# A change to a kernel

A Trainium2 kernel in Tile. Each change is traced through the code before it is run; then its result is given, and at the end why.

## The inputs

From the reference program:

~~~python
D_MODEL = 1024
BATCH = 1
SEQ = 1024
DEPTH = 1
CHUNK = 64
N_META = 16
Q_BLOCK = 128
D_MIX = D_MODEL
FOX_HEADS = 8
FOX_HEAD_DIM = 64
FOX_WIDTH = FOX_HEADS * FOX_HEAD_DIM
HG_HEADS = 4
HG_EXPAND = 128
HG_HEAD_V = (D_MIX - FOX_WIDTH) // HG_HEADS
HG_K = HG_HEADS * HG_EXPAND
HG_V = HG_HEADS * HG_HEAD_V
D_FF = -(-8 * D_MODEL // (3 * 256)) * 256
EPS = 1e-6
MASK_VALUE = -1e30
LOG_F_MIN = -30.0
IN_SIZES = (FOX_WIDTH, FOX_WIDTH, FOX_WIDTH, FOX_HEADS, HG_K, HG_K, HG_V, HG_V)
IN_COLS = sum(IN_SIZES)
kernel_name = "hymba_fox_hgrn2_hybrid_trunk"
_drawn_inputs = setup_inputs
def setup_inputs(seed: int = 0) -> dict:
    key = jax.random.key(seed)
    ks = jax.random.split(key, 14)
    nrm = lambda k, shape, s: jax.random.normal(k, shape, jnp.float32) * s
    return {
        "x": nrm(ks[0], (BATCH, SEQ, D_MODEL), 1.0),
        "meta": nrm(ks[1], (N_META, D_MODEL), 1.0),
        "norm_mix_w": 1.0 + nrm(ks[2], (DEPTH, D_MODEL), 0.02),
        "w_in": nrm(ks[3], (DEPTH, D_MODEL, IN_COLS), D_MODEL ** -0.5),
        "fox_f_bias": 2.0 + nrm(ks[4], (DEPTH, FOX_HEADS), 0.5),
        "hgrn_lb_raw": nrm(ks[5], (DEPTH, HG_K), 1.0),
        "hgrn_norm_w": 1.0 + nrm(ks[6], (DEPTH, HG_HEAD_V), 0.02),
        "w_out": nrm(ks[7], (DEPTH, D_MIX, D_MODEL), D_MIX ** -0.5),
        "norm_ffn_w": 1.0 + nrm(ks[8], (DEPTH, D_MODEL), 0.02),
        "w_ffn_gate": nrm(ks[9], (DEPTH, D_MODEL, D_FF), D_MODEL ** -0.5),
        "w_ffn_up": nrm(ks[10], (DEPTH, D_MODEL, D_FF), D_MODEL ** -0.5),
        "w_ffn_down": nrm(ks[11], (DEPTH, D_FF, D_MODEL), D_FF ** -0.5),
        "norm_final_w": 1.0 + nrm(ks[12], (D_MODEL,), 0.02),
    }
def setup_inputs(seed=0):
    import zlib
    import numpy as np
    out = dict(_drawn_inputs(seed))
    spreads = {}
    factors = {'meta': 3.198,
     'norm_mix_w': 3.728,
     'hgrn_norm_w': 6.38,
     'norm_ffn_w': 12.284,
     'norm_final_w': 8.34}
    for name, (base, spread) in spreads.items():
        noise = np.random.default_rng([zlib.crc32(name.encode()), seed]).standard_normal(out[name].shape)
        drawn = base * np.exp(spread * noise) if base else spread * noise
        out[name] = __import__('jax').numpy.asarray(drawn.astype(out[name].dtype))
    for name, factor in factors.items():
        out[name] = (out[name] * factor).astype(out[name].dtype)
    return out
~~~

## The kernel

This version passes the check below.

~~~python
from contextlib import ExitStack
import concourse.bass as bass
import concourse.tile as tile
from concourse import mybir
from concourse._compat import with_exitstack
from concourse.masks import make_identity
F32 = mybir.dt.float32
F32R = mybir.dt.float32r
I32 = mybir.dt.int32
AF = mybir.ActivationFunctionType
ALU = mybir.AluOpType
AX = mybir.AxisListType
PSUM = bass.MemoryType.PSUM
DRAM = bass.MemoryType.DRAM
P = 128
D = 1024
KT = D // P
META = 16
SEQ = 1024
L = META + SEQ
NT = SEQ // P
HEADS = 8
HD = 64
HGH = 4
DFF = 2816
FT = DFF // P
EPS = 1e-6
BIG = 1e30
ECLAMP = 2.0 ** 60
HF_MIN = -41.0
PRIO = 4000
LOG_F_MIN = -30.0
C_FQ, C_FK, C_FV, C_FF, C_HQ, C_HF, C_HI, C_HG = 0, 512, 1024, 1536, 1544, 2056, 2568, 3080
def f32(ap):
    return ap.bitcast(F32)
@with_exitstack
def hybrid_trunk(
    ctx: ExitStack,
    tc: tile.TileContext,
    x: bass.AP,
    meta: bass.AP,
    norm_mix_w: bass.AP,
    w_in: bass.AP,
    fox_f_bias: bass.AP,
    hgrn_lb_raw: bass.AP,
    hgrn_norm_w: bass.AP,
    w_out: bass.AP,
    norm_ffn_w: bass.AP,
    w_ffn_gate: bass.AP,
    w_ffn_up: bass.AP,
    w_ffn_down: bass.AP,
    norm_final_w: bass.AP,
    out: bass.AP,
):
    nc = tc.nc
    vec, act, pool, pe, sync = nc.vector, nc.scalar, nc.gpsimd, nc.tensor, nc.sync
    act.preload_act_table_set("natural_log_exp_and_others")
    dram = ctx.enter_context(tc.tile_pool(name="dram", bufs=1, space=DRAM))
    v_dram = dram.tile([NT + 1, P, HEADS, P], F32, name="v_dram")
    hv_dram = dram.tile([NT + 1, P, HGH * P], F32, name="hv_dram")
    nl_dram = dram.tile([HEADS, L], F32, name="nl_dram")
    mix_dram = dram.tile([KT, P, SEQ], F32, name="mix_dram")
    hT_dram = dram.tile([FT, P, SEQ], F32, name="hT_dram")
    h_dram = dram.tile([NT, P, D], F32, name="h_dram")
    left = lambda name, bufs=1: tc.tile_pool(name=name, bufs=bufs, side="left")
    right = lambda name, bufs=1: tc.tile_pool(name=name, bufs=bufs, side="right")
    const = ctx.enter_context(left("const"))
    ident = const.tile([P, P], F32, name="ident")
    make_identity(nc, ident)
    def keep(t, pattern, base, cm):
        pool.affine_select(out=t, in_=t, pattern=pattern, compare_op=ALU.is_ge, fill=0.0, base=base, channel_multiplier=cm)
    mbase = const.tile([P, P], F32, name="mbase")
    pool.memset(mbase, 1.0)
    mb3 = mbase.rearrange("p (a b) -> p a b", b=4)
    keep(mb3, [[4, 32], [1, 4]], 0, -1)
    keep(mb3, [[-4, 32], [0, 4]], 0, 1)
    mlev = {}
    for lev in (4, 8, 16):
        m = const.tile([P, 256], F32, name=f"mlev{lev}")
        pool.memset(m, 1.0)
        m4 = m.rearrange("p (c a b) -> p c a b", c=4, b=lev)
        keep(m4, [[0, 4], [-2 * lev, 64 // lev], [0, lev]], 0, 1)
        keep(m4, [[0, 4], [2 * lev, 64 // lev], [0, lev]], lev - 1, -1)
        mlev[lev] = m.bitcast(I32).rearrange("p (a b) -> p a b", b=lev)
    zero = const.tile([P, P], F32, name="zero")
    pool.memset(zero, 0.0)
    reset4 = const.tile([P, 512], F32, name="reset4")
    pool.memset(reset4, 1.0)
    pool.memset(reset4.rearrange("p (a b) -> p a b", b=4)[:, :, 0:1], 0.0)
    fbias = const.tile([P, HEADS], F32, name="fbias")
    sync.dma_start(out=fbias, in_=fox_f_bias[0, :].partition_broadcast(P))
    lbraw = const.tile([P, HGH], F32, name="lbraw")
    sync.dma_start(out=lbraw, in_=hgrn_lb_raw[0, :].rearrange("(h p) -> p h", p=P))
    hnw = const.tile([P, 1], F32, name="hnw")
    sync.dma_start(out=hnw, in_=hgrn_norm_w[0, :].rearrange("(p o) -> p o", o=1))
    lbe = const.tile([P, HGH], F32, name="lbe")
    vec.tensor_sub(lbe, lbraw, lbraw)
    act.activation(lbe, lbe, AF.Exp)
    lbs = const.tile([P, HGH], F32, name="lbs")
    vec.reciprocal(lbs, lbe)
    vec.tensor_mul(lbs, lbs, lbe)
    lb = const.tile([P, HGH], F32, name="lb")
    vec.tensor_sub(lb, lbs, lbs)
    omlb = const.tile([P, HGH], F32, name="omlb")
    vec.tensor_scalar(omlb, lb, -1.0, 1.0, ALU.mult, ALU.add)
    lnomlb = const.tile([P, HGH], F32, name="lnomlb")
    act.activation(lnomlb, omlb, AF.Ln)
    small = ctx.enter_context(left("small", 4))
    def rstd(ss, n, rows, width):
        v = small.tile([P, 8], F32, name="rs_v", tag="rs_v")[:rows, :width]
        y = small.tile([P, 8], F32, name="rs_y", tag="rs_y")[:rows, :width]
        t = small.tile([P, 8], F32, name="rs_t", tag="rs_t")[:rows, :width]
        vec.tensor_scalar(v, ss, 1.0 / n, EPS, ALU.mult, ALU.add)
        act.activation(y, v, AF.Ln)
        act.activation(y, y, AF.Exp, scale=-0.5)
        vec.tensor_mul(t, y, y)
        vec.tensor_mul(t, t, v)
        vec.tensor_scalar(t, t, -0.5, 1.5, ALU.mult, ALU.add)
        vec.tensor_mul(y, y, t)
        return y
    w1 = ctx.enter_context(left("w1", 2))
    uT_pool = left("uT")
    uT = uT_pool.__enter__()
    u = (uT.tile([P, KT, L], F32R, name="u_hi"), uT.tile([P, KT, L], F32R, name="u_lo"))
    ps_pool = tc.tile_pool(name="ps", bufs=2, space=PSUM)
    ps = ps_pool.__enter__()
    def bank(tag, bufs=None):
        return ps.tile([P, 512], F32, name=tag, tag=tag, **({"bufs": bufs} if bufs else {}))
    dense = lambda: bank("dense", 3)
    def split(hi, lo, src, hi_engine=None):
        if hi_engine is pool:
            pool.tensor_scalar(hi, src, 1.0, 0.0, ALU.mult, ALU.add)
        else:
            act.copy(hi, src)
        vec.tensor_sub(lo, src, f32(hi))
    def norm_transpose(u, xt, rows, wb, xn_pool, col):
        xn = xn_pool.tile([P, D], F32, name="xn", tag="xn")
        junk = xn
        ss = small.tile([P, 1], F32, name="ss", tag="ss")
        act.activation(junk[:rows], xt[:rows], AF.Square, accum_out=ss[:rows])
        r = rstd(ss[:rows], D, rows, 1)
        vec.scalar_tensor_tensor(xn[:rows], xt[:rows], r, wb[:rows], ALU.mult, ALU.mult)
        for g in range(2):
            pt = bank("tr")
            p3 = pt.rearrange("p (k t) -> p k t", t=P)
            for k in range(4):
                pe.transpose(p3[:, k, :rows], xn[:rows, (4 * g + k) * P:(4 * g + k + 1) * P], ident[:rows, :rows])
            hi = u[0][:, 4 * g:4 * g + 4, col:col + rows]
            act.copy(hi, p3[:, :, :rows])
            vec.tensor_sub(u[1][:, 4 * g:4 * g + 4, col:col + rows], p3[:, :, :rows], f32(hi))
    def load_m(c0, wsrc):
        st = w1.tile([P, KT, P], F32, name="w_st", tag="w_st")
        sync.dma_start(out=st, in_=wsrc.rearrange("(k p) c -> p k c", p=P)[:, :, c0:c0 + P])
        hi = w1.tile([P, KT, P], F32R, name="w_hi", tag="w_hi")
        lo = w1.tile([P, KT, P], F32R, name="w_lo", tag="w_lo")
        split(hi, lo, st)
        return hi, lo
    def after(ins, other):
        tc.add_manual_dep(ins.ins, other.ins.name,
                          mybir.DependencyInfo(mybir.DependencyClass.NoSync, mybir.DependencyReason.DATA), reason="order")
    def mm3(o, ah, al, bh, bl, first=True, last=True, skip=False):
        pe.matmul(o, lhsT=ah, rhs=bh, start=first, stop=False, skip_group_check=skip)
        pe.matmul(o, lhsT=ah, rhs=bl, start=False, stop=False, skip_group_check=skip)
        pe.matmul(o, lhsT=al, rhs=bh, start=False, stop=last, skip_group_check=skip)
    def form1(u, w, c0, n):
        o = dense()
        hi, lo = w
        for k in range(KT):
            mm3(o[:, :n], hi[:, k, :], lo[:, k, :], u[0][:, k, c0:c0 + n], u[1][:, k, c0:c0 + n], k == 0, k == KT - 1)
        return o[:, :n]
    FULL = ((0, 348), (348, 346), (694, 346))
    REAL = ((META, 512), (META + 512, 512))
    def load_w2(pool_, c0, n, name):
        res = []
        for j in range(4):
            st = w1.tile([P, 2, n], F32, name="w_st", tag="w_st")
            sync.dma_start(out=st, in_=w_in[0, j * 256:(j + 1) * 256, c0:c0 + n].rearrange("(k p) c -> p k c", p=P))
            hi = pool_.tile([P, 2, n], F32R, name=f"{name}h{j}", bufs=1)
            lo = pool_.tile([P, 2, n], F32R, name=f"{name}l{j}", bufs=1)
            split(hi, lo, st)
            res.append((hi, lo))
        return res
    def form2(w, col, c0, n):
        o = dense()
        for k in range(KT):
            wh, wl = w[k // 2]
            mm3(o[:, :n], u[0][:, k, col:col + P], u[1][:, k, col:col + P],
                wh[:, k % 2, c0:c0 + n], wl[:, k % 2, c0:c0 + n], k == 0, k == KT - 1)
        return o
    TILES = [(0, P, META), (NT, META, 0)] + [(t, P, META + t * P) for t in range(1, NT)]
    with right("w2h") as w2h, right("norm", 2) as npool:
        wb = npool.tile([P, D], F32, name="wb", bufs=1)
        whi = None
        for slot, rows, col in TILES:
            xt = npool.tile([P, D], F32, name="xt", tag="xt", bufs=3)
            sync.dma_start(out=xt[:rows], in_=meta if slot == NT else x[0, slot * P:(slot + 1) * P, :])
            if whi is None:
                sync.dma_start(out=wb, in_=norm_mix_w[0, :].partition_broadcast(P))
                whi = load_w2(w2h, C_HI, 512, "whi")
            norm_transpose(u, xt, rows, wb, npool, col)
            o = form2(whi, col, 0, 512)
            hvt = npool.tile([P, HGH * P], F32, name="hvt", tag="hvt")
            act.copy(hvt[:rows], o[:rows])
            sync.dma_start(out=hv_dram[slot, :rows], in_=hvt[:rows])
    fv_pool = left("fv", 2)
    fv = fv_pool.__enter__()
    hg_pool = right("hg", 2)
    hg = hg_pool.__enter__()
    def fox_v(wv, z, tiles):
        for slot, rows, col in tiles:
            oa = form2(wv, col, 0, 256)
            ob = form2(wv, col, 256, 264)
            vt = fv.tile([P, HEADS, P], F32R, name="vt", tag="vt")
            for g, o in ((0, oa), (1, ob)):
                src = o[:rows, 0:256].rearrange("p (h d) -> p h d", d=HD)
                act.copy(vt[:rows, 4 * g:4 * g + 4, 0:HD], src)
                vec.tensor_sub(vt[:rows, 4 * g:4 * g + 4, HD:P], src, f32(vt[:rows, 4 * g:4 * g + 4, 0:HD]))
            sync.dma_start(out=v_dram[slot, :rows], in_=f32(vt[:rows]))
            vec.tensor_add(z[:rows, slot, :], ob[:rows, 256:264], fbias[:rows])
    def fox_gates(z):
        az = fv.tile([P, NT + 1, HEADS], F32, name="az", bufs=1)
        act.activation(az, z, AF.Abs)
        act.activation(az, az, AF.Exp, scale=-1.0)
        act.activation(az, az, AF.Ln, bias=1.0)
        vec.tensor_scalar(z, z, 0.0, None, ALU.min)
        vec.tensor_sub(z, z, az)
        nlT = fv.tile([HEADS, L], F32, name="nlT", tag="vt")
        for (dst, slots) in ((0, (NT,)), (META, (0, 1, 2, 3)), (META + 512, (4, 5, 6, 7))):
            pt = bank("tr")
            rows = META if slots[0] == NT else P
            for j, s in enumerate(slots):
                pe.transpose(pt[:HEADS, j * P:j * P + rows], z[:rows, s, :], ident[:rows, :rows])
            act.copy(nlT[:, dst:dst + rows * len(slots)], pt[:HEADS, :rows * len(slots)])
        resetg = fv.tile([HEADS, L], F32, name="resetg", tag="vt")
        pool.memset(resetg, 1.0)
        for g in range(1, 4):
            pool.memset(resetg[:, META + 256 * g:META + 256 * g + 1], 0.0)
        vec.tensor_tensor_scan(nlT, resetg, nlT, 0.0, ALU.mult, ALU.add)
        sync.dma_start(out=nl_dram, in_=nlT)
    def hgrn_proj(h):
        g = hg.tile([P, L], F32, name="hg_g", tag="hg_g")
        nk = hg.tile([P, L], F32, name="hg_n", tag="hg_n")
        w = load_m(C_HF + h * P, w_in[0])
        for c0, n in FULL:
            o = form1(u, w, c0, n)
            xs = hg.tile([P, 512], F32, name="gx", tag="gx", bufs=1)[:, :n]
            e = hg.tile([P, 512], F32, name="ge", tag="ge")[:, :n]
            l = hg.tile([P, 512], F32, name="gs", tag="gs")[:, :n]
            gc = g[:, c0:c0 + n]
            vec.tensor_scalar(xs, o, HF_MIN, None, ALU.max)
            act.activation(e, xs, AF.Exp, scale=-1.0)
            act.activation(l, e, AF.Ln, bias=1.0)
            act.activation(gc, e, AF.Ln, bias=1.0, scale=lb[:, h:h + 1])
            vec.tensor_sub(gc, gc, l)
            vec.tensor_scalar(gc, gc, LOG_F_MIN, None, ALU.max)
            vec.scalar_tensor_tensor(nk[:, c0:c0 + n], xs, lnomlb[:, h:h + 1], l, ALU.subtract, ALU.add)
        qs, sgs = [], []
        for (c, sc, tag, lst) in ((C_HQ, float(P) ** -0.5, "hg_q", qs), (C_HG, 1.0, "hg_s", sgs)):
            w = load_m(c + h * P, w_in[0])
            for c0, n in REAL:
                o = form1(u, w, c0, n)
                e = hg.tile([P, 512], F32, name="ge", tag="ge")
                s = hg.tile([P, 512], F32, name="gs", tag="gs")
                act.activation(e, o, AF.Exp, scale=-1.0)
                pool.tensor_scalar(e, e, ECLAMP, 0.0, ALU.min, ALU.max)
                act.activation(s, e, AF.Ln, bias=1.0)
                act.activation(s, s, AF.Exp, scale=-1.0)
                q = hg.tile([P, 512], F32, name=tag, tag=tag)
                vec.scalar_tensor_tensor(q, o, sc, s, ALU.mult, ALU.mult)
                lst.append(q)
        return g, nk, qs, sgs
    def hgrn_compute(h, g, nk, qs, sgs):
        hv = hg.tile([P, NT + 1, P], F32, name="hv", tag="hv", bufs=1)
        sync.dma_start(out=hv[:, :NT, :], in_=hv_dram[:NT, :, h * P:(h + 1) * P].rearrange("t p c -> p t c"))
        sync.dma_start(out=hv[:META, NT, :], in_=hv_dram[NT, :META, h * P:(h + 1) * P])
        pm = hg.tile([P, META], F32, name="pm", tag="pm")
        vec.tensor_tensor_scan(pm, reset4[:, 1:2].to_broadcast([P, META]), g[:, :META], 0.0, ALU.mult, ALU.add)
        kdm = hg.tile([P, META], F32, name="kdm", tag="kdm")
        vec.tensor_add(kdm, pm, nk[:, :META])
        act.activation(kdm, kdm, AF.Exp, scale=-1.0, bias=pm[:, META - 1:META])
        pt = bank("tr")
        pe.transpose(pt[:META, :P], kdm, ident)
        kdmT = hg.tile([META, P], F32, name="kdmT", tag="kdmT", bufs=1)
        act.copy(kdmT, pt[:META, :P])
        pt = bank("tr")
        pe.matmul(pt[:, :P], lhsT=kdmT, rhs=hv[:META, NT, :], start=True, stop=True)
        S = hg.tile([P, P], F32, name="S", tag="S", bufs=3)
        act.copy(S, pt[:, :P])
        for un in range(2):
            col = META + 512 * un
            gu, nu, q = g[:, col:col + 512], nk[:, col:col + 512], qs[un]
            AT = hg.tile([P, 4, P], F32, name="AT", tag="AT")
            pool.memset(AT, 0.0)
            Pt = hg.tile([P, 512], F32, name="hP", tag="hP")
            vec.tensor_tensor_scan(Pt, reset4, gu, 0.0, ALU.mult, ALU.add)
            R = hg.tile([P, 512], F32, name="hR", tag="hR")
            E = hg.tile([P, 512], F32, name="hE", tag="hE")
            X = hg.tile([P, 512], F32, name="hX", tag="hX", bufs=3)
            Y = hg.tile([P, 512], F32, name="hY", tag="hY", bufs=1)
            P3 = Pt.rearrange("p (a b) -> p a b", b=4)
            E3 = E.rearrange("p (a b) -> p a b", b=4)
            R3 = R.rearrange("p (a b) -> p a b", b=4)
            vec.tensor_sub(E3, P3, P3[:, :, 1:2].to_broadcast([P, 128, 4]))
            vec.tensor_add(R, nu, E)
            act.activation(X, E, AF.Exp)
            act.activation(Y, R, AF.Exp, scale=-1.0)
            vec.tensor_sub(R3, R3, E3[:, :, 3:4].to_broadcast([P, 128, 4]))
            vec.tensor_mul(X, X, q)
            gb = bank("g")
            for c in range(4):
                pe.matmul(gb[:, c * P:(c + 1) * P], lhsT=Y[:, c * P:(c + 1) * P], rhs=X[:, c * P:(c + 1) * P], start=True, stop=True)
            vec.copy_predicated(AT, mbase.bitcast(I32).unsqueeze(1).to_broadcast([P, 4, P]), gb.rearrange("p (c t) -> p c t", t=P))
            def gram(lev, X, late):
                gb = bank("g")
                for c in range(4):
                    r = X[:, c * P:(c + 1) * P].rearrange("p (a s b) -> p a s b", s=2, b=lev)[:, :, 1, :]
                    m = pe.matmul(gb[:, c * 64:(c + 1) * 64], lhsT=X[:, c * P:(c + 1) * P], rhs=r, start=True, stop=True)
                    if c == 0:
                        after(m, late)
                g3 = gb[:, :256].rearrange("p (c t) -> p c t", t=64)
                if lev <= 16:
                    a = AT.rearrange("p c (a s b) -> p (c a) s b", s=2, b=lev)[:, :, 1, :]
                    vec.copy_predicated(a, mlev[lev], gb[:, :256].rearrange("p (a b) -> p a b", b=lev))
                elif lev == 32:
                    act.copy(AT[0:32, :, 32:64], g3[0:32, :, 0:32])
                    act.copy(AT[64:96, :, 96:128], g3[64:96, :, 32:64])
                else:
                    act.copy(AT[0:64, :, 64:128], g3[0:64, :, :])
            pending = None
            for lev in (4, 8, 16, 32, 64):
                nb = 256 // lev
                P4 = Pt.rearrange("p (a s b) -> p a s b", s=2, b=lev)
                R4 = R.rearrange("p (a s b) -> p a s b", s=2, b=lev)
                q4 = q.rearrange("p (a s b) -> p a s b", s=2, b=lev)
                X = hg.tile([P, 512], F32, name="hX", tag="hX", bufs=3)
                X4 = X.rearrange("p (a s b) -> p a s b", s=2, b=lev)
                act.activation(X4[:, :, 0, :], R4[:, :, 0, :], AF.Exp, scale=-1.0)
                act.activation(X4[:, :, 1, :], P4[:, :, 1, :], AF.Exp)
                vec.tensor_sub(R4[:, :, 0, :], R4[:, :, 0, :], P4[:, :, 1, lev - 1:lev].to_broadcast([P, nb, lev]))
                vec.tensor_add(P4[:, :, 1, :], P4[:, :, 1, :], P4[:, :, 0, lev - 1:lev].to_broadcast([P, nb, lev]))
                late = vec.tensor_mul(X4[:, :, 1, :], X4[:, :, 1, :], q4[:, :, 1, :])
                if pending is not None:
                    gram(*pending, late)
                pending = (lev, X)
            kd = hg.tile([P, 512], F32, name="hX", tag="hX", bufs=3)
            act.activation(kd, R, AF.Exp, scale=-1.0)
            act.activation(Pt, Pt, AF.Exp)
            qd = hg.tile([P, 512], F32, name="hY", tag="hY", bufs=1)
            late = vec.tensor_mul(qd, Pt, q)
            gram(*pending, late)
            pt = bank("tr")
            for c in range(4):
                pe.transpose(pt[:, c * P:(c + 1) * P], kd[:, c * P:(c + 1) * P], ident)
            kdT = hg.tile([P, 512], F32, name="hE", tag="hE")
            act.copy(kdT, pt)
            sb = bank("tr")
            for c in range(4):
                pe.matmul(sb[:, c * P:(c + 1) * P], lhsT=kdT[:, c * P:(c + 1) * P], rhs=hv[:, 4 * un + c, :], start=True, stop=True)
            ob = bank("o", 1)
            for c in range(4):
                oc = ob[:, c * P:(c + 1) * P]
                pe.matmul(oc, lhsT=AT[:, c, :], rhs=hv[:, 4 * un + c, :], start=True, stop=False)
                pe.matmul(oc, lhsT=qd[:, c * P:(c + 1) * P], rhs=S, start=False, stop=True)
                Sn = hg.tile([P, P], F32, name="S", tag="S", bufs=3)
                vec.scalar_tensor_tensor(Sn, S, Pt[:, c * P + P - 1:c * P + P], sb[:, c * P:(c + 1) * P], ALU.mult, ALU.add)
                S = Sn
            y = hg.tile([P, 512], F32, name="hE", tag="hE")
            ss = small.tile([P, 4], F32, name="oss", tag="oss")
            for c in range(4):
                act.activation(y[:, c * P:(c + 1) * P], ob[:, c * P:(c + 1) * P], AF.Square, accum_out=ss[:, c:c + 1])
            r = rstd(ss, P, P, 4)
            for c in range(4):
                act.activation(y[:, c * P:(c + 1) * P], ob[:, c * P:(c + 1) * P], AF.Copy, scale=r[:, c:c + 1])
            pt = bank("tr")
            for c in range(4):
                pe.transpose(pt[:, c * P:(c + 1) * P], y[:, c * P:(c + 1) * P], ident)
            zt = hg.tile([P, 512], F32, name="hX", tag="hX", bufs=3)
            vec.scalar_tensor_tensor(zt, pt, hnw[:, 0:1], sgs[un], ALU.mult, ALU.mult)
            sync.dma_start(out=mix_dram[4 + h, :, 512 * un:512 * un + 512], in_=zt)
    def fox_proj(p):
        KS = [fx.tile([P, L], F32R, name=f"KS{j}", tag=f"KS{j}") for j in range(2)]
        QA = [fx.tile([P, SEQ], F32R, name=f"QA{j}", tag=f"QA{j}") for j in range(2)]
        w = load_m(C_FK + p * P, w_in[0])
        for c0, n in FULL:
            o = form1(u, w, c0, n)
            for j in range(2):
                a, b = (slice(0, 64), slice(64, 128)) if j == 0 else (slice(64, 128), slice(0, 64))
                act.copy(KS[j][a, c0:c0 + n], o[a])
                vec.tensor_sub(KS[j][b, c0:c0 + n], o[a], f32(KS[j][a, c0:c0 + n]))
        w = load_m(C_FQ + p * P, w_in[0])
        for c0, n in REAL:
            o = form1(u, w, c0, n)
            q0 = c0 - META
            for j in range(2):
                a, b = (slice(0, 64), slice(64, 128)) if j == 0 else (slice(64, 128), slice(0, 64))
                act.activation(QA[j][a, q0:q0 + n], o[a], AF.Copy, scale=-0.125)
                vec.scalar_tensor_tensor(QA[j][b, q0:q0 + n], o[a], -0.125, f32(QA[j][a, q0:q0 + n]), ALU.mult, ALU.subtract)
        return KS, QA
    def fox_head_load(p, j):
        h = 2 * p + j
        vt = fx.tile([P, NT + 1, P], F32R, name=f"v{j}", tag=f"v{j}", bufs=1)
        sync.dma_start(out=f32(vt[:, :NT, :]), in_=v_dram[:NT, :, h, :].rearrange("t p c -> p t c"))
        sync.dma_start(out=f32(vt[:META, NT, :]), in_=v_dram[NT, :META, h, :])
        nl = fx.tile([P, L], F32, name=f"nl{j}", tag=f"nl{j}", bufs=1)
        sync.dma_start(out=nl, in_=nl_dram[h, :].partition_broadcast(P))
        tg = fx.tile([P, 4], F32, name=f"tg{j}", tag=f"tg{j}", bufs=2)
        vec.tensor_scalar(tg[:, 0:4], nl[:, META + 255::256], -1.0, None, ALU.mult)
        return vt, nl, tg
    CHUNKS = {144: (256,), 272: (272,), 400: (400,), 528: (264, 264), 656: (328, 328), 784: (392, 392), 912: (456, 456), 1040: (348, 346, 346)}
    def fox_group(p, j, g, KS, QA, vt, nl, tg, mixp):
        QB = fx.tile([P, 256], F32R, name="QB", tag="QB")
        qc = 256 * g
        sync.dma_start(out=f32(QB[0:64]), in_=f32(QA[64:128, qc:qc + 256]))
        sync.dma_start(out=f32(QB[64:128]), in_=f32(QA[0:64, qc:qc + 256]))
        rs = small.tile([P, 2], F32, name="rs", tag="rs")
        Ss = []
        for ii in range(2):
            i = 2 * g + ii
            n = META + P * (i + 1)
            dm = fx.tile([P, P], F32, name="dm", tag="dm")
            pool.affine_select(out=dm, in_=nl[:, n - P:n], pattern=[[-1, P]], compare_op=ALU.is_ge, fill=BIG, base=0, channel_multiplier=1)
            S = fx.tile([P, L], F32, name="S_", tag="S_", bufs=3)
            mx = small.tile([P, 4], F32, name="mx", tag="mx")
            c0, prev, m = 0, 3e38, 0
            for w in CHUNKS[n]:
                sc = bank("g")
                pe.matmul(sc[:, :w], lhsT=QA[:, P * i:P * (i + 1)], rhs=KS[:, c0:c0 + w], start=True, stop=False)
                pe.matmul(sc[:, :w], lhsT=QB[:, P * ii:P * (ii + 1)], rhs=KS[:, c0:c0 + w], start=False, stop=True)
                e = min(c0 + w, n - P)
                for a, b, bias in ((c0, e, nl[:, c0:e]), (n - P, n, dm)):
                    if b > c0 + w:
                        continue
                    vec.tensor_tensor_reduce(out=S[:, a:b], in0=sc[:, a - c0:b - c0], in1=bias, scale=1.0, scalar=prev,
                                             op0=ALU.add, op1=ALU.min, accum_out=mx[:, m:m + 1])
                    prev = mx[:, m:m + 1]
                    m += 1
                c0 += w
            act.activation(S[:, :n], S[:, :n], AF.Exp, scale=-1.0, bias=prev, accum_out=rs[:, ii:ii + 1])
            Ss.append(S)
        rr = small.tile([P, 2], F32, name="rr", tag="rr")
        vec.reciprocal(rr, rs)
        ob = bank("o", 1)
        def pv(tag, rows, nb, cols, blk):
            pt = bank("tr")
            for b in range(nb):
                for ii in range(2):
                    o = pt[:rows, b * 256 + ii * P:b * 256 + (ii + 1) * P]
                    c = cols + b * P
                    src = zero if c >= META + (2 * g + ii + 1) * P else Ss[ii][:, c:c + rows]
                    pe.transpose(o, src, ident)
            w = nb * 256
            PH = fx.tile([rows, w], F32R, name=tag + "H", tag=tag + "H", bufs=3 if rows == P else 1)
            PL = fx.tile([rows, w], F32R, name=tag + "L", tag=tag + "L", bufs=3 if rows == P else 1)
            act.copy(PH, pt[:rows, :w])
            return PH, PL, rows, nb, blk, vec.tensor_sub(PL, pt[:rows, :w], f32(PH))
        def pv_mm(PH, PL, rows, nb, blk, _, late):
            for b in range(nb):
                v = vt[:rows, blk + b, :]
                m = pe.matmul(ob[:, :256], lhsT=v, rhs=PH[:, b * 256:(b + 1) * 256], start=blk == NT, stop=False)
                if b == 0 and late is not None:
                    after(m, late)
                pe.matmul(ob[:, :256], lhsT=v, rhs=PL[:, b * 256:(b + 1) * 256], start=False, stop=blk + b == 2 * g + 1)
        pend = pv("M", META, 1, 0, NT)
        for b in range(g + 1):
            nxt = pv("P", P, 2, META + 2 * b * P, 2 * b)
            pv_mm(*pend, nxt[-1])
            pend = nxt
        pv_mm(*pend, None)
        rb = bank("tr")
        for ii in range(2):
            pe.transpose(rb[:HD, ii * P:(ii + 1) * P], rr[:, ii:ii + 1].to_broadcast([P, HD]), ident)
        t = fx.tile([HD, 256], F32, name="ot", tag="ot", bufs=1)
        act.copy(t, ob[HD:P, :256])
        vec.tensor_add(t, t, ob[0:HD, :256])
        vec.tensor_mul(mixp[j * HD:(j + 1) * HD], t, rb[:HD, :256])
        if g < 3:
            w = META + 256 * (g + 1)
            pool.tensor_scalar(nl[:, :w], nl[:, :w], 1.0, tg[:, g:g + 1], ALU.mult, ALU.add)
    def fox_compute(p, KS, QA):
        heads = [fox_head_load(p, j) for j in range(2)]
        for g in range(4):
            mixp = fx.tile([P, 256], F32, name="mixp", tag="mixp")
            for j in range(2):
                fox_group(p, j, g, KS[j], QA[j], *heads[j], mixp)
            sync.dma_start(out=mix_dram[p, :, 256 * g:256 * (g + 1)], in_=mixp)
    a = hgrn_proj(0)
    wv = load_w2(fv, C_FV, 520, "wv")
    z = fv.tile([P, NT + 1, HEADS], F32, name="z", bufs=1)
    vec.memset(z[:, NT, :], 0.0)
    for s in range(4):
        hgrn_compute(s, *a)
        if s < 3:
            a = hgrn_proj(s + 1)
        fox_v(wv, z, TILES[2 * s:2 * s + 2 if s < 3 else 9])
    fox_gates(z)
    fv_pool.__exit__(None, None, None)
    hg_pool.__exit__(None, None, None)
    fx_pool = right("fx", 2)
    fx = fx_pool.__enter__()
    for s in range(3):
        b = fox_proj(s)
        fox_compute(s, *b)
    b = fox_proj(3)
    uT_pool.__exit__(None, None, None)
    op_pool, wo_pool = left("op", 2), left("wo")
    op, wo = op_pool.__enter__(), wo_pool.__enter__()
    wos = []
    for k in range(KT):
        st = w1.tile([P, D], F32, name="w_st", tag="w_st")
        sync.dma_start(out=st, in_=w_out[0, k * P:(k + 1) * P, :])
        hi = wo.tile([P, D], F32R, name=f"woh{k}")
        lo = wo.tile([P, D], F32R, name=f"wol{k}")
        split(hi, lo, st)
        wos.append((hi, lo))
    fox_compute(3, *b)
    for t in range(NT):
        ts_ = slice(t * P, (t + 1) * P)
        mt = op.tile([P, KT, P], F32, name="mt", tag="mt", bufs=1)
        mh = op.tile([P, KT, P], F32R, name="mh", tag="mh", bufs=1)
        ml = op.tile([P, KT, P], F32R, name="ml", tag="ml", bufs=1)
        for a, b in ((4, 8), (0, 3), (3, 4)):
            sync.dma_start(out=mt[:, a:b, :], in_=mix_dram[a:b, :, ts_].rearrange("k p c -> p k c"))
            split(mh[:, a:b, :], ml[:, a:b, :], mt[:, a:b, :])
        ht = op.tile([P, D], F32, name="ht", tag="ht")
        sync.dma_start(out=ht, in_=x[0, ts_, :])
        os_ = (dense(), dense())
        order = (4, 5, 6, 7, 0, 1, 2, 3)
        for ks in (order[:7], order[7:]):
            for half in range(2):
                hs = slice(512 * half, 512 * half + 512)
                for k in ks:
                    mm3(os_[half], mh[:, k, :], ml[:, k, :], wos[k][0][:, hs], wos[k][1][:, hs], k == 4, k == 3)
        for half in range(2):
            hs = slice(512 * half, 512 * half + 512)
            vec.tensor_add(ht[:, hs], ht[:, hs], os_[half])
        sync.dma_start(out=h_dram[t], in_=ht)
    fx_pool.__exit__(None, None, None)
    blocks = {}
    def block(pool_, name):
        blocks[name] = (pool_.tile([P, 4, 512], F32R, name=f"{name}_hi"), pool_.tile([P, 4, 512], F32R, name=f"{name}_lo"))
    def put(name, t, src):
        c = slice(t * P, (t + 1) * P)
        split(blocks[name][0][:, :, c], blocks[name][1][:, :, c], src)
    u2a_pool = right("u2a")
    u2a = u2a_pool.__enter__()
    for name in ("B11", "B21", "B22"):
        block(u2a, name)
    wb2 = op.tile([P, D], F32, name="wb2", bufs=1)
    sync.dma_start(out=wb2, in_=norm_ffn_w[0, :].partition_broadcast(P))
    def norm2(t):
        ht = op.tile([P, D], F32, name="h2", tag="ht")
        sync.dma_start(out=ht, in_=h_dram[t])
        xn = op.tile([P, D], F32, name="xn", tag="xn", bufs=1)
        ss = small.tile([P, 1], F32, name="ss", tag="ss")
        act.activation(xn, ht, AF.Square, accum_out=ss)
        r = rstd(ss, D, P, 1)
        vec.scalar_tensor_tensor(xn, ht, r, wb2, ALU.mult, ALU.mult)
        s = op.tile([P, KT, P], F32, name="sT", tag="mt", bufs=1)
        for g in range(2):
            pt = bank("tr")
            for k in range(4):
                pe.transpose(pt[:, k * P:(k + 1) * P], xn[:, (4 * g + k) * P:(4 * g + k + 1) * P], ident)
            act.copy(s[:, 4 * g:4 * g + 4, :], pt.rearrange("p (k t) -> p k t", t=P))
        return s
    for t in range(4):
        s0 = norm2(t)
        put("B11", t, s0[:, :4, :])
        put("B21", t, s0[:, 4:, :])
    wo_pool.__exit__(None, None, None)
    u2b_pool = right("u2b")
    u2b = u2b_pool.__enter__()
    for name in ("T2", "T3", "T1", "T4"):
        block(u2b, name)
    for t in range(4):
        c = slice(t * P, (t + 1) * P)
        s1 = norm2(t + 4)
        b12, b22 = s1[:, :4, :], s1[:, 4:, :]
        put("B22", t, b22)
        ta = op.tile([P, KT, P], F32, name="ta", tag="mh", bufs=1)
        t1, t2 = ta[:, :4, :], ta[:, 4:, :]
        vec.tensor_sub(t1, b12, f32(blocks["B11"][0][:, :, c]))
        vec.tensor_sub(t1, t1, f32(blocks["B11"][1][:, :, c]))
        vec.tensor_sub(t2, b22, t1)
        put("T2", t, t2)
        vec.tensor_sub(b12, b22, b12)
        put("T3", t, b12)
        put("T1", t, t1)
        vec.tensor_sub(t2, t2, f32(blocks["B21"][0][:, :, c]))
        vec.tensor_sub(t2, t2, f32(blocks["B21"][1][:, :, c]))
        put("T4", t, t2)
    op_pool.__exit__(None, None, None)
    ps_pool.__exit__(None, None, None)
    ps2 = ctx.enter_context(tc.tile_pool(name="ps2", bufs=8, space=PSUM))
    fw = ctx.enter_context(left("fw", 2))
    def bank2():
        return ps2.tile([P, 512], F32, name="pb", tag="pb")
    def tmp(tag, dtype=F32, bufs=2):
        return fw.tile([P, 512], dtype, name=tag, tag=tag, bufs=bufs)
    def split_tmp(src):
        hi, lo = tmp("bh", F32R, 8), tmp("bl", F32R, 8)
        split(hi, lo, src)
        return [(hi[:, k * P:(k + 1) * P], lo[:, k * P:(k + 1) * P]) for k in range(4)]
    def product(o, a, name, first_, last, skip=False):
        bh, bl = blocks[name]
        for k in range(4):
            mm3(o, a[k][0], a[k][1], bh[:, k, :], bl[:, k, :], first_ and k == 0, last and k == 3, skip)
    for m in range(FT):
        sts = []
        for wsrc in (w_ffn_gate, w_ffn_up):
            st = w1.tile([P, KT, P], F32, name="w_st", tag="w_st")
            sync.dma_start(out=st, in_=wsrc[0].rearrange("(k p) c -> p k c", p=P)[:, :, m * P:(m + 1) * P])
            sts.append(st)
        gt, ut = sts
        hi = w1.tile([P, KT, P], F32R, name="w_hi", tag="w_hi")
        lo = w1.tile([P, KT, P], F32R, name="w_lo", tag="w_lo")
        split(hi, lo, gt)
        A1 = [(hi[:, k, :], lo[:, k, :]) for k in range(KT)]
        flat = lambda t, j: t[:, 4 * j:4 * j + 4, :].rearrange("p k c -> p (k c)")
        A11, A12, A21, A22 = flat(gt, 0), flat(gt, 1), flat(ut, 0), flat(ut, 1)
        S1, S2, S3, S4 = (tmp("sS", F32, 5) for _ in range(4))
        vec.tensor_add(S1, A21, A22)
        vec.tensor_sub(S2, S1, A11)
        vec.tensor_sub(S3, A11, A21)
        vec.tensor_sub(S4, A12, S2)
        c11 = bank2()
        product(c11, A1[:4], "B11", True, True)
        p1 = tmp("p1")
        act.copy(p1, c11)
        product(c11, A1[4:], "B21", False, True, True)
        p6 = bank2()
        product(p6, split_tmp(S2), "T2", True, True)
        vec.tensor_add(p1, p1, p6)
        p7 = bank2()
        product(p7, split_tmp(S3), "T3", True, True)
        u3 = tmp("u3")
        vec.tensor_add(u3, p1, p7)
        c12 = bank2()
        product(c12, split_tmp(S1), "T1", True, True)
        c22 = tmp("c22")
        vec.tensor_add(c22, u3, c12)
        product(c12, split_tmp(S4), "B22", False, True, True)
        vec.tensor_add(p1, p1, c12)
        p4 = bank2()
        product(p4, split_tmp(A22), "T4", True, True)
        vec.tensor_sub(u3, u3, p4)
        g0 = tmp("g0")
        act.activation(g0, c11, AF.Silu)
        vec.tensor_mul(g0, g0, u3)
        sync.dma_start(out=hT_dram[m, :, 0:512], in_=g0)
        act.activation(p1, p1, AF.Silu)
        vec.tensor_mul(p1, p1, c22)
        sync.dma_start(out=hT_dram[m, :, 512:1024], in_=p1)
    tc.keep_in_program_order(act.preload_act_table_set("natural_log_exp_and_others"))
    KEEP = range(10, FT)
    STREAM = range(0, 10)
    HEAD = [0, 10, 1, 11, 2, 12, 3, 13, 4, 14, 5, 15, 6, 16, 7, 17, 8, 18, 9]
    TAIL = [19, 20, 21]
    u2b_pool.__exit__(None, None, None)
    u2a_pool.__exit__(None, None, None)
    dk = ctx.enter_context(right("dk"))
    kept = {}
    wb3 = dk.tile([P, D], F32, name="wb3")
    sync.dma_start(out=wb3, in_=norm_final_w.partition_broadcast(P))
    def load_down(k):
        if k in kept:
            return kept[k]
        st = w1.tile([P, D], F32, name="w_st", tag="w_st")
        sync.dma_start(out=st, in_=w_ffn_down[0, k * P:(k + 1) * P, :])
        if k in KEEP:
            hi = dk.tile([P, D], F32R, name=f"dh{k}")
            lo = dk.tile([P, D], F32R, name=f"dl{k}")
            kept[k] = (hi, lo)
        else:
            hi = w1.tile([P, D], F32R, name="w_hi", tag="w_hi")
            lo = w1.tile([P, D], F32R, name="w_lo", tag="w_lo")
        split(hi, lo, st)
        return hi, lo
    def load_h(k, half):
        st = tmp("sS", F32, 5)
        sync.dma_start(out=st, in_=hT_dram[k, :, 512 * half:512 * half + 512])
        hi, lo = tmp("bh", F32R, 8), tmp("bl", F32R, 8)
        split(hi, lo, st)
        return hi, lo
    for half in range(2):
        os_ = [[bank2() for n in range(2)] for t in range(4)]
        def down(k, w, h, t):
            c = slice(t * P, (t + 1) * P)
            for n in range(2):
                hs = slice(512 * n, 512 * n + 512)
                mm3(os_[t][n], h[0][:, c], h[1][:, c], w[0][:, hs], w[1][:, hs], k == HEAD[0], k == TAIL[-1])
        for k in HEAD:
            w, h = load_down(k), load_h(k, half)
            for t in range(4):
                down(k, w, h, t)
        tail = [(k, load_down(k), load_h(k, half)) for k in TAIL]
        for t in range(4):
            tt = 4 * half + t
            ht = dk.tile([P, D], F32, name="ht", tag="ht", bufs=2)
            sync.dma_start(out=ht, in_=h_dram[tt])
            for k, w, h in tail:
                down(k, w, h, t)
            y = dk.tile([P, D], F32, name="y", tag="y", bufs=1)
            ss = small.tile([P, 2], F32, name="ss2", tag="ss2")
            for n in range(2):
                hs = slice(512 * n, 512 * n + 512)
                vec.tensor_add(ht[:, hs], ht[:, hs], os_[t][n])
                act.activation(y[:, hs], ht[:, hs], AF.Square, accum_out=ss[:, n:n + 1])
            vec.tensor_add(ss[:, 0:1], ss[:, 0:1], ss[:, 1:2])
            r = rstd(ss[:, 0:1], D, P, 1)
            for n in range(2):
                hs = slice(512 * n, 512 * n + 512)
                vec.scalar_tensor_tensor(ht[:, hs], ht[:, hs], r, wb3[:, hs], ALU.mult, ALU.mult)
                sync.dma_start(out=out[0, tt * P:(tt + 1) * P, hs], in_=ht[:, hs])
_INS = ["x", "meta", "norm_mix_w", "w_in", "fox_f_bias", "hgrn_lb_raw", "hgrn_norm_w", "w_out",
        "norm_ffn_w", "w_ffn_gate", "w_ffn_up", "w_ffn_down", "norm_final_w"]
def kernel(**inputs):
    import numpy as _np
    import concourse.bacc as _bacc
    import concourse.tile as _tile
    from concourse.bass_utils import run_bass_kernel_spmd as _run
    nc = _bacc.Bacc("TRN2", target_bir_lowering=False, num_devices=1)
    arrays, args = {}, []
    for name in _INS:
        a = _np.ascontiguousarray(inputs[name])
        arrays[f"in_{name}_dram"] = a
        args.append(nc.dram_tensor(f"in_{name}_dram", a.shape, mybir.dt.from_np(a.dtype), kind="ExternalInput").ap())
    args.append(nc.dram_tensor("out_0_dram", (1, SEQ, D), F32, kind="ExternalOutput").ap())
    with _tile.TileContext(nc) as tc:
        hybrid_trunk(tc, *args)
    r = _run(nc, [arrays], core_ids=[0])
    return r.results[0]["out_0_dram"]
~~~

## The check

Each version is built for the chip and then run in the instruction-level simulator with its race detector on. The run must end, and the outputs must be finite and agree with the reference within bounds. A version can fail by a data race, a semaphore race, a deadlock, NaN or inf, wrong values, a read of memory that it has not written, or a refusal by the build. The simulator fills memory that was never written with NaN and refuses most reads of bytes that still belong to an earlier tile. Tile gives a tile its slot at its first write; tiles of one tag take their slots in the order in which the code first writes them, while other ready work may be reordered; a deadlock over slots is found when the kernel is built.

## Change 1, to the kernel above

~~~diff
--- before.py
+++ after.py
@@ -67,26 +67,8 @@
     const = ctx.enter_context(left("const"))
     ident = const.tile([P, P], F32, name="ident")
     make_identity(nc, ident)
-    def keep(t, pattern, base, cm):
-        pool.affine_select(out=t, in_=t, pattern=pattern, compare_op=ALU.is_ge, fill=0.0, base=base, channel_multiplier=cm)
-    mbase = const.tile([P, P], F32, name="mbase")
-    pool.memset(mbase, 1.0)
-    mb3 = mbase.rearrange("p (a b) -> p a b", b=4)
-    keep(mb3, [[4, 32], [1, 4]], 0, -1)
-    keep(mb3, [[-4, 32], [0, 4]], 0, 1)
-    mlev = {}
-    for lev in (4, 8, 16):
-        m = const.tile([P, 256], F32, name=f"mlev{lev}")
-        pool.memset(m, 1.0)
-        m4 = m.rearrange("p (c a b) -> p c a b", c=4, b=lev)
-        keep(m4, [[0, 4], [-2 * lev, 64 // lev], [0, lev]], 0, 1)
-        keep(m4, [[0, 4], [2 * lev, 64 // lev], [0, lev]], lev - 1, -1)
-        mlev[lev] = m.bitcast(I32).rearrange("p (a b) -> p a b", b=lev)
     zero = const.tile([P, P], F32, name="zero")
     pool.memset(zero, 0.0)
-    reset4 = const.tile([P, 512], F32, name="reset4")
-    pool.memset(reset4, 1.0)
-    pool.memset(reset4.rearrange("p (a b) -> p a b", b=4)[:, :, 0:1], 0.0)
     fbias = const.tile([P, HEADS], F32, name="fbias")
     sync.dma_start(out=fbias, in_=fox_f_bias[0, :].partition_broadcast(P))
     lbraw = const.tile([P, HGH], F32, name="lbraw")
@@ -206,6 +188,24 @@
     fv = fv_pool.__enter__()
     hg_pool = right("hg", 2)
     hg = hg_pool.__enter__()
+    def keep(t, pattern, base, cm):
+        pool.affine_select(out=t, in_=t, pattern=pattern, compare_op=ALU.is_ge, fill=0.0, base=base, channel_multiplier=cm)
+    mbase = hg.tile([P, P], F32, name="mbase", bufs=1)
+    pool.memset(mbase, 1.0)
+    mb3 = mbase.rearrange("p (a b) -> p a b", b=4)
+    keep(mb3, [[4, 32], [1, 4]], 0, -1)
+    keep(mb3, [[-4, 32], [0, 4]], 0, 1)
+    mlev = {}
+    for lev in (4, 8, 16):
+        m = hg.tile([P, 256], F32, name=f"mlev{lev}", bufs=1)
+        pool.memset(m, 1.0)
+        m4 = m.rearrange("p (c a b) -> p c a b", c=4, b=lev)
+        keep(m4, [[0, 4], [-2 * lev, 64 // lev], [0, lev]], 0, 1)
+        keep(m4, [[0, 4], [2 * lev, 64 // lev], [0, lev]], lev - 1, -1)
+        mlev[lev] = m.bitcast(I32).rearrange("p (a b) -> p a b", b=lev)
+    reset4 = hg.tile([P, 512], F32, name="reset4", bufs=1)
+    pool.memset(reset4, 1.0)
+    pool.memset(reset4.rearrange("p (a b) -> p a b", b=4)[:, :, 0:1], 0.0)
     def fox_v(wv, z, tiles):
         for slot, rows, col in tiles:
             oa = form2(wv, col, 0, 256)
@@ -378,8 +378,9 @@
             vec.scalar_tensor_tensor(zt, pt, hnw[:, 0:1], sgs[un], ALU.mult, ALU.mult)
             sync.dma_start(out=mix_dram[4 + h, :, 512 * un:512 * un + 512], in_=zt)
     def fox_proj(p):
-        KS = [fx.tile([P, L], F32R, name=f"KS{j}", tag=f"KS{j}") for j in range(2)]
-        QA = [fx.tile([P, SEQ], F32R, name=f"QA{j}", tag=f"QA{j}") for j in range(2)]
+        fxk = fxks[p % 2]
+        KS = [fxk.tile([P, L], F32R, name=f"KS{j}", tag=f"KS{j}") for j in range(2)]
+        QA = [fxk.tile([P, SEQ], F32R, name=f"QA{j}", tag=f"QA{j}") for j in range(2)]
         w = load_m(C_FK + p * P, w_in[0])
         for c0, n in FULL:
             o = form1(u, w, c0, n)
@@ -497,9 +498,12 @@
     hg_pool.__exit__(None, None, None)
     fx_pool = right("fx", 2)
     fx = fx_pool.__enter__()
+    fxk_pools = (right("fxk1"), right("fxk0"))
+    fxks = [p_.__enter__() for p_ in fxk_pools][::-1]
     for s in range(3):
         b = fox_proj(s)
         fox_compute(s, *b)
+    fxk_pools[1].__exit__(None, None, None)
     b = fox_proj(3)
     uT_pool.__exit__(None, None, None)
     op_pool, wo_pool = left("op", 2), left("wo")
@@ -513,7 +517,21 @@
         split(hi, lo, st)
         wos.append((hi, lo))
     fox_compute(3, *b)
-    for t in range(NT):
+    fxk_pools[0].__exit__(None, None, None)
+    fx_pool.__exit__(None, None, None)
+    blocks = {}
+    def block(pool_, name):
+        blocks[name] = (pool_.tile([P, 4, 512], F32R, name=f"{name}_hi"), pool_.tile([P, 4, 512], F32R, name=f"{name}_lo"))
+    def put(name, t, src):
+        c = slice(t * P, (t + 1) * P)
+        split(blocks[name][0][:, :, c], blocks[name][1][:, :, c], src)
+    u2a_pool = right("u2a")
+    u2a = u2a_pool.__enter__()
+    for name in ("B11", "B21", "B22", "T2", "T3"):
+        block(u2a, name)
+    wb2 = op.tile([P, D], F32, name="wb2", bufs=1)
+    sync.dma_start(out=wb2, in_=norm_ffn_w[0, :].partition_broadcast(P))
+    def out_proj(t):
         ts_ = slice(t * P, (t + 1) * P)
         mt = op.tile([P, KT, P], F32, name="mt", tag="mt", bufs=1)
         mh = op.tile([P, KT, P], F32R, name="mh", tag="mh", bufs=1)
@@ -534,60 +552,61 @@
             hs = slice(512 * half, 512 * half + 512)
             vec.tensor_add(ht[:, hs], ht[:, hs], os_[half])
         sync.dma_start(out=h_dram[t], in_=ht)
-    fx_pool.__exit__(None, None, None)
-    blocks = {}
-    def block(pool_, name):
-        blocks[name] = (pool_.tile([P, 4, 512], F32R, name=f"{name}_hi"), pool_.tile([P, 4, 512], F32R, name=f"{name}_lo"))
-    def put(name, t, src):
-        c = slice(t * P, (t + 1) * P)
-        split(blocks[name][0][:, :, c], blocks[name][1][:, :, c], src)
-    u2a_pool = right("u2a")
-    u2a = u2a_pool.__enter__()
-    for name in ("B11", "B21", "B22"):
-        block(u2a, name)
-    wb2 = op.tile([P, D], F32, name="wb2", bufs=1)
-    sync.dma_start(out=wb2, in_=norm_ffn_w[0, :].partition_broadcast(P))
-    def norm2(t):
-        ht = op.tile([P, D], F32, name="h2", tag="ht")
-        sync.dma_start(out=ht, in_=h_dram[t])
-        xn = op.tile([P, D], F32, name="xn", tag="xn", bufs=1)
-        ss = small.tile([P, 1], F32, name="ss", tag="ss")
-        act.activation(xn, ht, AF.Square, accum_out=ss)
-        r = rstd(ss, D, P, 1)
-        vec.scalar_tensor_tensor(xn, ht, r, wb2, ALU.mult, ALU.mult)
-        s = op.tile([P, KT, P], F32, name="sT", tag="mt", bufs=1)
+        return ht
+    def norm2(t, ht=None):
+        if ht is None:
+            ht = op.tile([P, D], F32, name="h2", tag="h2")
+            sync.dma_start(out=ht, in_=h_dram[t])
+        s = op.tile([P, KT, P], F32, name="sT", tag="sT", bufs=1)
+        junk = s.rearrange("p k c -> p (k c)")
+        ss = small.tile([P, 2], F32, name="ss2", tag="ss2")
+        for half in range(2):
+            hs = slice(512 * half, 512 * half + 512)
+            act.activation(junk[:, hs], ht[:, hs], AF.Square, accum_out=ss[:, half:half + 1])
+        vec.tensor_add(ss[:, 0:1], ss[:, 0:1], ss[:, 1:2])
+        r = rstd(ss[:, 0:1], D, P, 1)
+        xn = op.tile([P, D], F32, name="xn", tag="h2")
         for g in range(2):
+            hs = slice(512 * g, 512 * g + 512)
+            vec.scalar_tensor_tensor(xn[:, hs], ht[:, hs], r, wb2[:, hs], ALU.mult, ALU.mult)
             pt = bank("tr")
             for k in range(4):
                 pe.transpose(pt[:, k * P:(k + 1) * P], xn[:, (4 * g + k) * P:(4 * g + k + 1) * P], ident)
             act.copy(s[:, 4 * g:4 * g + 4, :], pt.rearrange("p (k t) -> p k t", t=P))
         return s
-    for t in range(4):
-        s0 = norm2(t)
-        put("B11", t, s0[:, :4, :])
-        put("B21", t, s0[:, 4:, :])
-    wo_pool.__exit__(None, None, None)
-    u2b_pool = right("u2b")
-    u2b = u2b_pool.__enter__()
-    for name in ("T2", "T3", "T1", "T4"):
-        block(u2b, name)
-    for t in range(4):
+    def pair_a(t, s1, ta):
         c = slice(t * P, (t + 1) * P)
-        s1 = norm2(t + 4)
         b12, b22 = s1[:, :4, :], s1[:, 4:, :]
+        t1, t2 = ta[:, :4, :], ta[:, 4:, :]
         put("B22", t, b22)
-        ta = op.tile([P, KT, P], F32, name="ta", tag="mh", bufs=1)
-        t1, t2 = ta[:, :4, :], ta[:, 4:, :]
         vec.tensor_sub(t1, b12, f32(blocks["B11"][0][:, :, c]))
         vec.tensor_sub(t1, t1, f32(blocks["B11"][1][:, :, c]))
         vec.tensor_sub(t2, b22, t1)
         put("T2", t, t2)
         vec.tensor_sub(b12, b22, b12)
         put("T3", t, b12)
-        put("T1", t, t1)
         vec.tensor_sub(t2, t2, f32(blocks["B21"][0][:, :, c]))
         vec.tensor_sub(t2, t2, f32(blocks["B21"][1][:, :, c]))
-        put("T4", t, t2)
+    tas = [None] * 4
+    for t in range(NT):
+        ht = out_proj(t)
+        if t == NT - 1:
+            wo_pool.__exit__(None, None, None)
+        s_ = norm2(t, ht if t == NT - 1 else None)
+        if t < 4:
+            put("B11", t, s_[:, :4, :])
+            put("B21", t, s_[:, 4:, :])
+        else:
+            p_, tag = ((w1, "w_hi"), (w1, "w_lo"), (op, "mt"), (op, "mh"))[t - 4]
+            tas[t - 4] = p_.tile([P, KT, P], F32, name=f"ta{t}", tag=tag, **({"bufs": 1} if p_ is op else {}))
+            pair_a(t - 4, s_, tas[t - 4])
+    u2b_pool = right("u2b")
+    u2b = u2b_pool.__enter__()
+    for name in ("T1", "T4"):
+        block(u2b, name)
+    for j, name in ((0, "T1"), (4, "T4")):
+        for t in range(4):
+            put(name, t, tas[t][:, j:j + 4, :])
     op_pool.__exit__(None, None, None)
     ps_pool.__exit__(None, None, None)
     ps2 = ctx.enter_context(tc.tile_pool(name="ps2", bufs=8, space=PSUM))
~~~

### Trace

1. The diff, in order.
 - Hunk 1 removes `keep`, `mbase`, `mlev*` and `reset4` from `const`.
 - Hunk 2 recreates them in `hg`, each with bufs=1.
 - Hunk 3 takes KS0/KS1/QA0/QA1 from `fxks[p % 2]`.
 - Hunk 4 opens `fxk1` and `fxk0` on the right, and closes `fxk0` after three passes.
 - Hunk 5 closes `fxk1` and `fx`, opens `u2a` with five blocks before the output projection, and makes that loop body `out_proj(t)`.
 - Hunk 6 rewrites `norm2` (tags h2, sT, ss2), adds `pair_a`, fuses both loops, holds four `ta` tiles in tags w_hi, w_lo, mt and mh, closes `wo` at t=7, and opens `u2b` with T1 and T4 afterwards.

2. Hunks 1 and 2: is a moved mask read before it is written or after its pool ends? The first users are `hgrn_compute(0)` (`reset4[:, 1:2]`, then `mbase` and `mlev`), after the memsets and `keep` calls. The last is `hgrn_compute(3)`, before `hg_pool.__exit__`. The fox part uses only `zero` and `ident`, which remain in `const`. The Pool engine both memsets and selects on the same partitions of SBUF, with dependencies that Tile tracks. This closes at `hg_pool.__exit__`.

3. Space while `hg` is open, bytes per partition.
 - Left: `const` 512+512+32+7*32 = 1280; `small` 9 tags*4*32 = 1152; `w1` 2*(4160+4096+4096) = 24704; together 27136. `uT` is 66560 and `fv` is 33280+288+288+8320 = 42176. Left total: 135872.
 - Right: hg_g and hg_n 16640, gx 2048, ge/gs 8192, hg_q/hg_s 8192, hv 4608, pm/kdm 256, kdmT 512, S 1536, AT 4096, hP/hR/hE 12288, hX 6144, hY 2048, masks 5632. Right total: 72192.
 - Sum: 208064. The Trainium skill's SBUF page gives about 208 KiB usable. It fits, with about 4,800 to spare.

4. Hunks 3 and 4: does the pool order follow the stack? The tuple enters fxk1, then fxk0, and `[::-1]` makes `fxks = [fxk0, fxk1]`. Passes 0, 1, 2 and 3 take fxk0, fxk1, fxk0 and fxk1. `fxk_pools[1]` is fxk0, the last entered, and its last user is `fox_compute(2)`. Pass 3 uses fxk1, which remains open. Pass 2 writes KS0 in fxk0 after pass 0's reads, and those reads do not depend on pass 2. `fx` is 50624 and each fxk 16512. With `uT` the sum is 93696+50624+33024 = 177344. It fits.

5. Hunk 5, space with `wo` open. `op` holds mt, mh, ml, wb2 and sT once and ht and h2 twice: 9*4096 = 36864. `wo` is 16*4096 = 65536. Left: 27136+36864+65536 = 129536. During `fox_compute(3)` the right has 50624+16512, total 196672. With `u2a` the right has 5*2*8192 = 81920, total 211456. The gap is about 1,400 bytes, so it still fits.

6. `norm2`: is sT written twice wrongly? The squares go into `junk`, a view of sT, and the transposed copies overwrite it later, a tracked write after write. `xn` in tag h2 has two slots, and h2's loaded `ht` ends with its reads. At t=7 the tile from `out_proj` is passed directly. `ss2` is [P,2], and both columns are filled before the add. In `pair_a`, t1 and t2 are kept and only b12 is overwritten, after T2's subtraction has read what it needs. B11 and B21 of columns 0..3 are written at t=0..3 and read at t=4..7. The arithmetic matches the old order: T1 receives t1 and T4 receives the reduced t2.

7. Where the `ta` tiles live: `p_, tag = ((w1, "w_hi"), (w1, "w_lo"), (op, "mt"), (op, "mh"))[t - 4]`. t=4 takes w_hi and t=5 takes w_lo, each a two-slot tag with nothing else written in it until the FFN. t=6 takes (op, "mt") with bufs=1, and t=7 takes (op, "mh") with bufs=1. The question is which later tile of those tags is first written before the `ta` tile's last read.

8. Trip t=6: `out_proj(6)` writes and reads mt. Then `pair_a(2, ...)` first writes ta6 in mt's only slot. Its last reads are `put("T1", 2, tas[2][:, 0:4, :])` and `put("T4", 2, tas[2][:, 4:8, :])`, after the loop.
 Trip t=7: `out_proj(7)` begins with `mt = op.tile(..., tag="mt", bufs=1)` and three DMAs into it. That tile follows ta6 in the tag's order, so it cannot get the slot until both puts have read ta6.

9. Can the scheduler issue those puts before `out_proj(7)`? Ready work may be reordered, so the question is whether T1 and T4 can get their memory. `u2b` needs 2*2*8192 = 32768 bytes on the right. With `wo` held, only about 1,400 bytes are free beneath `u2a`, so `u2b` must lie over bytes of `wo`, the topmost left pool. Every wo tile is read by `mm3(os_[half], mh[:, k, :], ..., wos[k][0][:, hs], wos[k][1][:, hs], ...)` at every t, t=7 included, and `wo_pool.__exit__` comes after `out_proj(7)`. No put into the overlapping part can go early.

10. Is the overlap certain to reach a block that ta6's release needs? T1 and T4, hi and lo, are four tiles of 8192, and only about 1,400 bytes lie outside `wo`. None fits outside, so each put into T1 or T4 waits for at least one `wo` tile.
 The cycle is:
 - mt of t=7 waits for ta6's release.
 - ta6's release waits for the T1 and T4 puts of column 2.
 - those puts wait for `wo` bytes to be released.
 - these wait for t=7's matmuls.
 - the matmuls read mh and ml, split from mt of t=7.

11. The rest, briefly. ta7 in mh is first written after `out_proj(7)` has read mh, and nothing later takes that tag, so it closes. ta4 and ta5 are read before the FFN's second trip needs their slots, so they close. FFN space is 27136+29*2048+114688 = 201216, which fits. `op` closes after the puts, in stack order.

12. Weighing: masks, the fxk stack, arithmetic and space totals close. The one fault is the slot cycle through tag mt, `u2b` and `wo`. It rests on bufs=1 and on the byte totals, not on timing, so it holds on every schedule and should be met when slots are assigned in the build. The forecast is a deadlock.

Verdict before the run: it deadlocks (chance of passing: 4 in 100).

### Result

The version deadlocked.

~~~text
DeadlockException: Deadlock detected!
Tile w_st_8098 (needed by I-8099, InstDMACopy from kernel.py::630) is waiting for a slot of tag 'w_st' (without tag= or offset=, a tile's tag is its name) of pool 'w1' (bufs=2); all of that tag's slots are held by w_st_7957, w_st_7959.
Tile mt_7815 (needed by I-7818, InstDMACopy from kernel.py::540) is waiting for a slot of tag 'mt' (without tag= or offset=, a tile's tag is its name) of pool 'op' (bufs=1); all of that tag's slots are held by ta6_7802.
If the tiles on a line above must be live at the same time, raise bufs= for their tag or give some of them another tag.
  line 747, in kernel: with _tile.TileContext(nc) as tc:
~~~

## Trying a fix

Steps 8 to 10 found this fault: `mt_7815` is trip 7's `mt`, and `ta6_7802` holds its only slot. `w_st_8098` is FFN trip 1 waiting behind trip 0. A repair can hold ta6 outside `mt`; `w_hi` has a second idle slot and costs no bytes.

~~~diff
--- before.py
+++ after.py
@@ -598,5 +598,5 @@
             put("B21", t, s_[:, 4:, :])
         else:
-            p_, tag = ((w1, "w_hi"), (w1, "w_lo"), (op, "mt"), (op, "mh"))[t - 4]
+            p_, tag = ((w1, "w_hi"), (w1, "w_lo"), (w1, "w_hi"), (op, "mh"))[t - 4]
             tas[t - 4] = p_.tile([P, KT, P], F32, name=f"ta{t}", tag=tag, **({"bufs": 1} if p_ is op else {}))
             pair_a(t - 4, s_, tas[t - 4])
~~~

ta4 and ta6 fill the two `w_hi` slots, so trip 7's `mt` waits only for trip 6's reads, and `wo` can be released. The next `w_hi` tiles belong to the FFN and wait for the T1 and T4 puts, which need nothing from the FFN. Sizes are unchanged at 4096 bytes, so the gap of about 1,400 bytes stays. The remaining risk is a second fault that the deadlock hid, perhaps in the tightly packed pools. Chance of passing: 91 in 100.

The patched version passed the check.

The pass confirms that moving ta6 out of `mt` is enough, and no second fault showed; the patched version was not run on a chip. The patch cures the fault and keeps all of the change. It gives up only a free `w_hi` slot: the FFN's first `w_hi` tile, which had that slot free before, now waits for the puts of ta4 or of ta6. Reading `w_st_8098` as FFN trip 1 is likely from the numbers. ta7 in `mh` needs no mending.

## Why change 1 failed

The deciding rule comes from the check's statement: tiles of one tag are first written in code order, so a bufs=1 tag cannot pass a held tile by, whatever the scheduler reorders. In the kernel before the change, `ta` sat in `mh` and was put into all its blocks in its own trip, after the output loop and with `wo` closed. No reader of it waited for memory that a later trip had to free.

On a chip. The build stops while the instructions are being ordered, so no program exists and nothing reaches a chip.

The trace in hindsight. The forecast was right. Steps 8 to 10 decided it, and they hold: the single `mt` slot, ta6's late readers, and the about 1,400 free bytes that keep `u2b` on top of `wo`. The message confirms the ta6 hold; the `u2b` and `wo` links rest on the byte count. Step 6 is false where it says "t1 and t2 are kept and only b12 is overwritten": t2 is overwritten as well, by the two subtractions of B21 after `put("T2", t, t2)`, as the same step then admits with "the reduced t2". The outcome does not hang on it. The patched version keeps the masks, the fxk order and the pool sizes, and its pass bears out that they close.

To carry over. When a change keeps a tile alive past its loop in a tag that the loop also uses, check whether a later trip needs the slot that the tile holds (with bufs=1 the tag's next tile does), and whether the readers that free the tile need memory which only that later trip can release.
